# A change to a kernel

A Trainium2 kernel in raw Bass. Each change is traced through the code before it is run; then its result is given, and at the end why.

## The inputs

From the reference program:

~~~python
D_MODEL = 1024
BATCH = 1
SEQ = 1024
DEPTH = 1
N_ATTN_HEADS = 8
HEAD_DIM = 64
ATTN_WIDTH = N_ATTN_HEADS * HEAD_DIM
CONV_GROUPS = 8
CONV_WIDTH = 512
CONV_K = 3
D_FF = 4 * D_MODEL
PLE_DIM = 256
Q_BLOCK = 128
EPS = 1e-6
SPLIT_SIZES = (ATTN_WIDTH, ATTN_WIDTH, ATTN_WIDTH, CONV_WIDTH, CONV_WIDTH, CONV_WIDTH, D_MODEL, D_MODEL)
SPLIT_POINTS = tuple(int(v) for v in np.cumsum(SPLIT_SIZES)[:-1])
D_IN = sum(SPLIT_SIZES)
DEPTH_2 = 2
N_MEM = 256
BLOCK_Q = 128
MIX_WIDTH = D_MODEL
MEM_WIDTH = D_MODEL // 4
MAIN_WIDTH = MIX_WIDTH - MEM_WIDTH
MEM_HEADS = 4
MEM_DIM = MEM_WIDTH // MEM_HEADS
MLA_V = 64
MLA_HEADS = MAIN_WIDTH // MLA_V
MLA_NOPE = 64
MLA_ROPE = 32
MLA_QK = MLA_NOPE + MLA_ROPE
Q_LORA = 384
KV_LORA = 256
ROPE_THETA = 10000.0
MAX_POS_OFFSET = 4096
FOX_DIM = 64
FOX_HEADS = MAIN_WIDTH // FOX_DIM
N_A = (DEPTH_2 + 1) // 2
N_B = DEPTH_2 // 2
A_IN = Q_LORA + KV_LORA + MLA_ROPE + MEM_WIDTH + MIX_WIDTH
_drawn_inputs = setup_inputs
def setup_inputs(seed=0):
    out = dict(first_inputs(seed))
    for name, value in second_inputs(seed + 1).items():
        if name != "x":
            out[name + "_2"] = value
    return out
def setup_inputs(seed=0):
    import zlib
    import numpy as np
    out = dict(_drawn_inputs(seed))
    spreads = {}
    factors = {'g_ple': 8.0,
     'norm_pre_2': 5.145,
     'norm_post_2': 7.744,
     'mem_norm_2': 8.0,
     'q_norm_a_2': 8.0,
     'kv_norm_a_2': 8.0}
    for name, (base, spread) in spreads.items():
        noise = np.random.default_rng([zlib.crc32(name.encode()), seed]).standard_normal(out[name].shape)
        drawn = base * np.exp(spread * noise) if base else spread * noise
        out[name] = __import__('jax').numpy.asarray(drawn.astype(out[name].dtype))
    for name, factor in factors.items():
        out[name] = (out[name] * factor).astype(out[name].dtype)
    return out
~~~

## The kernel

This version passes the check below. Parts that the changes do not touch are left out, as marked.

~~~python
from contextlib import ExitStack
import numpy as np
import concourse.bass as bass
from concourse import mybir
F32 = mybir.dt.float32
F32R = mybir.dt.float32r
I32 = mybir.dt.int32
ALU = mybir.AluOpType
ACT = mybir.ActivationFunctionType
AX = mybir.AxisListType
P = 128
S = 1024
D = 1024
KT = D // P
HALF = 512
N_MEM = 256
EPS = 1e-6
SB_PAIRS = 4
# ... lines 19 to 22 left out
FOX_PAIRS = 6
MAIN_TILES = 6
# ... lines 25 to 29 left out
C_ID, C_ONE, C_TRI, C_REST = 0, 128, 256, 384
# ... lines 31 to 33 left out
C_EPS = 1552
N_CONST = 1554
V_PRE, V_POST, V_MLP, V_POSTMLP, V_PLE = 0, 8, 16, 24, 32
V_PRE2, V_POST2, V_MEM = 40, 56, 72
V_QN, V_KVN = 80, 83
# ... lines 39 to 46 left out
TOTAL_SLABS = sum(N_SLABS.values())
class Tally:
    def __init__(self):
        self.counts = {}
    def now(self, what):
        return self.counts.get(what if isinstance(what, str) else id(what), 0)
    def take(self, what, k=1):
        before = self.now(what)
        self.counts[what if isinstance(what, str) else id(what)] = before + k
        return before
    def next(self, what, k=1):
        return self.take(what, k) + k
def program(nc, wall, vecs, consts, xt, pt, memt, pos, spill_x, spill_o, spill_out, spill_gate, out):
# ... lines 60 to 62 left out
    def sem(name):
        return ctx.enter_context(nc.semaphore(name))
# ... lines 65 to 73 left out
    wh = sb("wh", [P, 2, KT, P], F32R)
    wl = sb("wl", [P, 2, KT, P], F32R)
    with nc.sbuf_tensor("xold_t", [P, KT, S], F32) as xold_t, nc.sbuf_tensor("z_t", [P, KT, S], F32) as z_t:
# ... lines 77 to 79 left out
                                      for n in ("qa2_h", "qa2_l", "ka2_h", "ka2_l"))
        va2_h, va2_l = (second.enter_context(nc.sbuf_tensor(n, [P, 8, 64], F32R)) for n in ("va2_h", "va2_l"))
# ... lines 82 to 88 stand in the diff
        with ExitStack() as s:
            if unit or extra:
                s.enter_context(nc.sbuf_tensor(name + "_below", [P, unit * UNIT // 4 + extra // 4], F32))
            t = s.enter_context(nc.sbuf_tensor(name, shape, dt))
        return t
    assert region + UNITS * UNIT <= nc.sbuf_usable_end, (region, nc.sbuf_usable_end)
    gate_t = z_t
    ident, ones = con[:, C_ID:C_ID + P], con[:, C_ONE:C_ONE + P]
    x_t = at(0, "x_t", [P, KT, S], F32)
    y_t = at(8, "y_t", [P, KT, S], F32)
    sq = [at(24 + i, f"sq{i}", [P, S], F32) for i in range(2)]
    diag = at(26, "diag", [P, S], F32)
    nt = [at(22 + i, f"nt{i}", [P, S], F32) for i in range(2)]
    pads = [(at(8 + 4 * i, f"qp_h{i}", [P, 2, S], F32R), at(10 + 4 * i, f"qp_l{i}", [P, 2, S], F32R)) for i in range(2)]
# ... lines 103 to 134 left out
    prob = [[at(16, "prob00", [P, S], F32), at(17, "prob01", [P, S], F32)],
            [at(22, "prob10", [P, S], F32), at(23, "prob11", [P, S], F32)]]
# ... lines 137 to 148 stand in the diff
    qf = at(19, "qf", [P, S], F32)
    ang = [at(26, "ang0", [P, S], F32), at(19, "ang1", [P, S], F32), at(18, "ang2", [P, S], F32)]
    posi = at(15, "posi", [P, S], I32)
    kf = [(at(4 + 2 * i, f"kf_h{i}", [P, S], F32R), at(5 + 2 * i, f"kf_l{i}", [P, S], F32R)) for i in range(2)]
    vf = [(at(18 + 2 * i, f"vf_h{i}", [P, 8, P], F32R), at(19 + 2 * i, f"vf_l{i}", [P, 8, P], F32R)) for i in range(2)]
    fvt = at(0, "fvt", [P, S], F32)
# ... lines 155 to 164 stand in the diff
    raw_in, out_in = [sem(f"raw_in{i}") for i in range(2)], [sem(f"out_in{i}") for i in range(4)]
    ot_out, spill_done, end_out = map(sem, ("ot_out", "spill_done", "end_out"))
    w_high, w_split, slab_begun, work_done = map(sem, ("w_high", "w_split", "slab_begun", "work_done"))
    work_free = [sem(f"work_free{i}") for i in range(2)]
    act_end, dve_end, act_chain, dve_chain = map(sem, ("act_end", "dve_end", "act_chain", "dve_chain"))
    const_ready = sem("const_ready")
    high_ready, tile_ready, tile_split = map(sem, ("high_ready", "tile_ready", "tile_split"))
    sq_ready, sq_used, rt_ready, diag_ready = map(sem, ("sq_ready", "sq_used", "rt_ready", "diag_ready"))
    nt_ready, nh_ready, norm_ready = map(sem, ("nt_ready", "nh_ready", "norm_ready"))
    upd_ready, final_ready = map(sem, ("upd_ready", "final_ready"))
    ln_ready, sp_ready, sph_ready, spl_ready = map(sem, ("ln_ready", "sp_ready", "sph_ready", "spl_ready"))
    tri_done, d_ready, pwh_ready, pwl_ready = map(sem, ("tri_done", "d_ready", "pwh_ready", "pwl_ready"))
    av_done, oh_ready, o_ready = map(sem, ("av_done", "oh_ready", "o_ready"))
    abs_ready, ea_ready, pw_ready, rest_done = map(sem, ("abs_ready", "ea_ready", "pw_ready", "rest_done"))
    z_done, z_free, piece_done, piece_free = map(sem, ("z_done", "z_free", "piece_done", "piece_free"))
    op_left, o_in = map(sem, ("op_left", "o_in"))
# ... lines 181 to 188 stand in the diff
        n = t.next("end")
        eng.wait_ge(act_end, n)
        eng.wait_ge(dve_end, n)
    SB_UNITS = []
    for pair in range(SB_PAIRS):
# ... lines 194 to 202 left out
        pair, u = divmod(step, NU // SB_PAIRS)
# ... lines 204 to 211 left out
    def attention_steps(heads, pieces):
        table, group = pieces
        steps = []
# ... lines 215 to 224 stand in the diff
        return [(0, min(keys, HALF))] + ([(HALF, keys)] if keys > HALF else [])
    @block.sync
    def _(sp):
        sp.dma_start(con[:], consts).then_inc(init_in, 16)
        sp.dma_start(vec[:], vecs).then_inc(init_in, 16)
        for k in range(KT):
            sp.dma_start(x_t[:, k, :], xt[k * P:(k + 1) * P, :]).then_inc(x_in[k], 16)
# ... lines 232 to 245 left out
    def _(pool):
# ... lines 247 to 259 left out
        if TOTAL_SLABS % 2:
            last = TOTAL_SLABS - 1
            split(0, (8 * last + 16, last, last + 1))
    @block.tensor
    def _(pe):
        t = Tally()
        def work():
            w = t.take("work")
            if w >= 2:
                pe.wait_ge(work_free[w % 2], w // 2)
            return w, w % 2
        def evacuated(w):
            pe.wait_ge(work_free[w % 2], w // 2 + 1)
        def slab():
            s = t.take("slab")
            pe.wait_ge(w_split, s + 1)
            t.fresh = True
            return s % 2
# ... lines 278 to 290 left out
        def product(ks, rh, rl, n=S, ready=None, sl=None):
            sl = slab() if sl is None else sl
            w, slot = work()
            proj(slot, sl, ks, rh, rl, n, ready)
            return w
        def transposes(src, n):
# ... lines 297 to 299 left out
            m.then_inc(work_done, 1)
            return w
        def square_sums(k, ktiles, n, bank=0):
            pe.wait_ge(sq_ready, t.next(sq_ready))
            if k == 0:
                pe.matmul(ob[:, bank, 0:8], zero_r[:, :].bitcast(F32), ones[:, 0:8], start=True, stop=True, skip_group_check=True)
            at_slot = t.take("sq") % 2
            for j in range(n // P):
                m = pe.matmul(ob[:, bank, j:j + 1], sq[at_slot][:, j * P:(j + 1) * P], ones[:, 0:1],
                              start=False, stop=True, skip_group_check=True)
# ... lines 310 to 320 stand in the diff
            norm_row(n)
# ... lines 322 to 327 left out
        def norm_tiles(ktiles):
            base = t.take(norm_ready, ktiles)
            return lambda i: pe.wait_ge(norm_ready, base + i + 1)
# ... lines 331 to 333 left out
        ready = norm_tiles(KT)
# ... lines 335 to 402 left out
        for piece in ("q", "k", "v", "vt"):
# ... lines 404 to 437 left out
        def from_split(ktiles):
            base = t.take(tile_split, ktiles)
            return lambda i: pe.wait_ge(tile_split, base + i + 1)
        ready = from_split(KT)
# ... lines 442 to 444 left out
        ready = norm_tiles(KT)
# ... lines 446 to 465 left out
        ready = from_split(2)
# ... lines 467 to 478 left out
        ready = norm_tiles(KT)
        for layer in range(2):
# ... lines 481 to 488 left out
        ready = norm_tiles(KT)
        def attend(heads, pieces, project, q_of, k_of, v_of, rows, keys_of, causal, bias=None):
# ... lines 491 to 524 left out
            def values(n, g, j):
# ... lines 526 to 531 left out
                last = j == keys_of(c) // 256 - 1
# ... lines 533 to 540 left out
            for now, before, piece, following in attention_steps(heads, pieces):
# ... lines 542 to 551 left out
                if piece:
                    project(piece, following)
                for j in range(groups):
                    values(before, turned[j], j)
# ... lines 556 to 588 stand in the diff
        state = {}
        def latent_piece(piece, h):
            if piece == "q":
                state["slab"] = slab()
# ... lines 593 to 598 left out
        for piece in ("q", "kv", "vt"):
# ... lines 600 to 605 left out
        ready = norm_tiles(KT)
        memory_attention(1, ready)
        product(range(KT), hh, hl)
        def fox_piece(piece, pair):
# ... lines 610 to 612 left out
            else:
                state[piece] = product(range(KT), hh, hl)
        for piece in ("q", "k", "v", "vt"):
            fox_piece(piece, 0)
# ... lines 617 to 623 stand in the diff
    ccol = lambda c, rows=slice(0, P): con[rows, c:c + 1]
    LO, HI = slice(0, 64), slice(64, P)
    @block.scalar
    def _(act):
        t = Tally()
        def work():
            w = t.take("work")
            act.wait_ge(work_done, w + 1)
            return w, w % 2
        def skip(n=1):
            t.take("work", n)
        def evacuated(w):
            act.wait_ge(work_free[w % 2], w // 2 + 1)
        def chain(ins):
            ins.then_inc(act_chain, 1)
            act.wait_ge(act_chain, t.next(act_chain))
        def copy(out_, in_, scale=1.0):
            return act.activation(out_, in_, ACT.Copy, scale=scale)
        def take_out(dst, func=ACT.Copy, n=S, **kw):
            w, slot = work()
            act.activation(dst, ps[:, slot, 0:n], func, **kw).then_inc(work_free[slot], 1)
            return w
        def square(src, n=S):
            i = t.take(sq_used)
            if i >= 2:
                act.wait_ge(sq_used, i - 1)
# ... lines 650 to 663 stand in the diff
            copy(dst, ps[:, slot, :]).then_inc(work_free[slot], 1)
        def norm_tiles(ktiles, n, dst):
            for k in range(ktiles):
                act.wait_ge(nt_ready, t.next(nt_ready))
                copy(dst[:, k, :], nt[k % 2][:, 0:n]).then_inc(nh_ready, 1)
        def updated():
            base = t.take(upd_ready, KT)
            return lambda i: act.wait_ge(upd_ready, base + i + 1)
        def q_pair(q):
            w, slot = work()
            copy(q[LO, 0, :], ps[LO, slot, :], SCALE_64)
            copy(q[HI, 1, :], ps[HI, slot, :], SCALE_64).then_inc(high_ready, 1)
# ... lines 676 to 690 left out
        for piece in ("q", "k", "v", "vt"):
            w, slot = work()
            sb_take(piece, 0, slot, work_free[slot])
        for step in range(NU + 4):
# ... lines 695 to 738 left out
            piece, _, tiles, pair, number = sb_piece(step)
# ... lines 740 to 751 left out
        base = t.take(tile_ready, KT)
        for m in range(KT):
            if base + m > 0:
                act.wait_ge(tile_ready, base + m)
# ... lines 756 to 758 left out
        act.wait_ge(work_done, t.now("work"))
        act.wait_ge(tile_ready, base + KT)
        act.dma_start(x_t[:, :, :], xt.rearrange("(k p) s -> p k s", p=P)).then_inc(xold_in, 16)
        for k in range(KT):
            copy(hh[:, k, :], mix_t[:, k, :]).then_inc(high_ready, 1)
# ... lines 764 to 770 stand in the diff
        for c in range(nch + 1):
            if c < nch:
                for j in range(2):
                    take_out(fr[:, :], ACT.Relu)
                    act.wait_ge(tile_ready, t.next(tile_ready))
                    copy(f_h[c % 2][:, j, :], ff[:, :]).then_inc(high_ready, 1)
# ... lines 777 to 781 left out
            elif c == nch:
                for m in range(KT):
                    w = t.take("work")
                    evacuated(w)
# ... lines 786 to 792 stand in the diff
        act.wait_ge(p_in, 16)
        for k in range(2):
            copy(p_h[:, k, :], p_t[:, k, :]).then_inc(high_ready, 1)
        for m in range(KT):
            take_out(y_t[:, m, :])
        base = t.take(tile_ready, KT)
        for m in range(KT):
            if m > 0:
                act.wait_ge(tile_ready, base + m)
# ... lines 802 to 805 left out
        spilled = [0]
# ... lines 807 to 815 left out
        for layer in range(2):
            for j in range(2):
                w, slot = work()
                copy(km_h[layer][:, j, :], ps[:, slot, 0:N_MEM]).then_inc(high_ready, 1)
            for j in range(2):
                take_out(mv[:, :], n=N_MEM)
                w, slot = work()
# ... lines 823 to 829 stand in the diff
                g = t.take("pt")
                act.wait_ge(pt_done, g + 1)
                copy(pt_h[g % 2][:, :], aux[:, g % 2, :]).then_inc(pth_ready, 1)
            for now, before, piece, following in attention_steps(heads, pieces):
                groups = keys_of(before % 4) // 256 if before is not None else 0
                for i in range(2):
                    if i < groups:
                        turned()
                    if now is not None:
                        keys = keys_of(now % 4)
                        w = t.take("work")
                        j = (2 * now + i) % 4
                        act.wait_ge(nm_ready, t.next(nm_ready))
                        act.activation(prob[now % 2][i][:, 0:keys], ps[:, w % 2, 0:keys], ACT.Exp, bias=nm[:, j:j + 1],
                                       scale=1.0, accum_out=rsum[:, j:j + 1]).then_inc(work_free[w % 2], 1)
                if piece:
                    project(piece, following)
                for _ in range(2, groups):
                    turned()
                if before is not None:
                    h, c = divmod(before, 4)
                    rows = (LO, HI)[h % 2]
                    o = t.take("oa")
                    act.wait_ge(oa_done, o + 1)
                    if c == 0 and h % 2 == 0:
                        if t.now(ot_out) > 0:
                            act.wait_ge(ot_out, t.now(ot_out))
                    copy(ot[rows, c * 256:(c + 1) * 256], ob[0:64, o % 2, 0:256]).then_inc(oa_taken, 1)
                    if c == 3 and h % 2 == 1:
# ... lines 859 to 940 stand in the diff
                copy(qf[LO, :], ps[LO, slot, :], SCALE_MLA).then_inc(qn_ready, 1)
                act.wait_ge(rope_ready, t.next(rope_ready))
                copy(qa[h % 2][0][:, :], qf[:, :]).then_inc(high_ready, 1)
            elif piece == "kv":
                w, slot = work()
                chain(copy(kvf[:, :], ps[:, slot, :]))
                copy(ka[h % 2][0][LO, :], kvf[LO, :]).then_inc(high_ready, 1)
            else:
                w, slot = work()
                copy(va[h % 2][0][:, :, :], ps[:, slot, :].rearrange("p (k f) -> p k f", k=8)[:, :, 64:P]).then_inc(high_ready, 1)
# ... lines 951 to 964 stand in the diff
        evacuated(w)
        chain(act.activation(fe[:, :], fx[:, :], ACT.Abs))
        chain(act.activation(fe[:, :], fe[:, :], ACT.Exp, scale=-1.0))
        act.activation(fe[:, :], fe[:, :], ACT.Ln, bias=ccol(C_ONE), scale=1.0).then_inc(ln_ready, 1)
        def fox_piece(piece, pair):
            if piece == "q":
                q_pair(pads[pair % 2][0])
            elif piece == "k":
                w, slot = work()
                copy(kf[pair % 2][0][:, :], ps[:, slot, :]).then_inc(high_ready, 1)
            elif piece == "v":
                take_out(fvt[:, :])
# ... lines 977 to 987 stand in the diff
        def work():
            w = t.take("work")
            dve.wait_ge(work_done, w + 1)
            return w, w % 2
        def skip(n=1):
            t.take("work", n)
        def evacuated(w):
            dve.wait_ge(work_free[w % 2], w // 2 + 1)
# ... lines 996 to 998 left out
        def chain(ins):
            dve.wait_ge(dve_chain, link(ins))
        def low(dst, src, hi):
            return dve.tensor_tensor(dst, src, hi.bitcast(F32), ALU.subtract)
# ... lines 1003 to 1042 stand in the diff
                i = dve.memset(q[LO, 1, :].bitcast(F32), 0.0)
            return i
        def q_pair(q_high, q_low):
            w, slot = work()
            dve.wait_ge(high_ready, t.next(high_ready))
            for h, rows in ((0, LO), (1, HI)):
                i = dve.scalar_tensor_tensor(out=q_low[rows, h, :], in0=ps[rows, slot, :], scalar=SCALE_64,
                                             in1=q_high[rows, h, :].bitcast(F32), op0=ALU.mult, op1=ALU.subtract)
            i.then_inc(work_free[slot], 1)
# ... lines 1052 to 1073 left out
        for piece in ("q", "k", "v", "vt"):
            w, slot = work()
            sb_take(piece, 0, slot, work_free[slot])
        for step in range(NU + 4):
# ... lines 1078 to 1124 left out
            piece, _, tiles, pair, number = sb_piece(step)
# ... lines 1126 to 1189 left out
        for m in range(KT):
# ... lines 1191 to 1193 left out
            dve.tensor_tensor(x_t[:, m, :], x_t[:, m, :], pg[:, :], ALU.add).then_inc(tile_ready, 1)
        barrier(dve, t, dve_end)
        norm(m_t, KT, N_MEM, V_MEM, m_h, m_l)
        for layer in range(2):
            for j in range(2):
                w, slot = work()
                low_out(km_l[layer][:, j, :], km_h[layer][:, j, :], ps[:, slot, 0:N_MEM], slot)
            for j in range(2):
                skip()
                w, slot = work()
# ... lines 1204 to 1210 stand in the diff
                i = (2 * n + qi) % 4
                dve.tensor_reduce(nm[:, i:i + 1], ps[:, slot, 0:keys_of(n % 4)], AX.X, ALU.max, negate=True).then_inc(nm_ready, 1)
                return w
            def normed(n, qi, w):
                i = (2 * n + qi) % 4
                evacuated(w)
                chain(dve.reciprocal(rinv[:, i:i + 1], rsum[:, i:i + 1]))
                p = prob[n % 2][qi][:, 0:keys_of(n % 4)]
                dve.tensor_scalar(p, p, rinv[:, i:i + 1], None, ALU.mult).then_inc(pn_ready, 1)
            def turned():
                g = t.take("pt")
                dve.wait_ge(pth_ready, t.next(pth_ready))
                low(pt_l[g % 2][:, :], aux[:, g % 2, :], pt_h[g % 2][:, :]).then_inc(ptl_ready, 1)
            def forget_terms(n):
                h, c = divmod(n, 4)
                dve.tensor_scalar(a_head[:, c * 256:(c + 1) * 256], a_base[:, c * 256:(c + 1) * 256], ccol(C_HEAD + h),
                                  None, ALU.mult).then_inc(ahead_ready, 1)
            if forget:
                forget_terms(0)
            for now, before, piece, following in attention_steps(heads, pieces):
                groups = keys_of(before % 4) // 256 if before is not None else 0
                ws = []
                for i in range(2):
                    if now is not None:
                        ws.append(maximum(now, i))
                    if i < groups:
                        turned()
                if forget and now is not None and now + 1 < 4 * heads:
                    forget_terms(now + 1)
                for i in range(2):
                    if now is not None:
                        normed(now, i, ws[i])
                    if i + 2 < groups and not piece:
                        turned()
                if piece:
# ... lines 1246 to 1265 stand in the diff
                low(y_l[:, m, :], g, y_h[:, m, :]).then_inc(tile_split, 1)
            skip(KT)
            dve.wait_ge(xold_in, 32 if gain == V_POST2 else 48)
            update(z_t, xold_t, x_t, gain, ready)
        def rope(slot, dst):
            chain(dve.tensor_tensor(dst[64:96, :], ps[64:96, slot, :], trig[64:96, :], ALU.mult))
            chain(dve.tensor_tensor(ps[64:96, slot, :], ps[96:P, slot, :], trig[96:P, :], ALU.mult))
# ... lines 1273 to 1279 stand in the diff
        chain(dve.tensor_copy(a0, posi[HI, :]))
        chain(dve.tensor_scalar(a1, a0, ccol(C_INV, HI), None, ALU.mult))
        chain(dve.tensor_scalar(a2, a1, 1.0 / (2 * np.pi), None, ALU.mult))
# ... lines 1283 to 1289 left out
        for c in (c1, c2, c3):
# ... lines 1291 to 1301 stand in the diff
        rope(slot, qf).then_inc(work_free[slot], 1)
        evacuated(w)
        dve.tensor_scalar(trig[HI, :], trig[HI, :], SCALE_MLA, None, ALU.mult)
        barrier(dve, t, dve_end)
        dve.wait_ge(high_ready, t.next(high_ready))
        for high, rest in ((ka_h, ka_l), (ka2_h, ka2_l)):
            low(rest[64:96, :], qf[64:96, :], high[64:96, :])
            last = low(rest[96:P, :], qf[64:96, :], high[64:96, :])
        chain(last)
        def latent_piece(piece, h):
            if piece == "q":
                w, slot = work()
                dve.wait_ge(qn_ready, t.next(qn_ready))
                dve.tensor_tensor(qf[HI, :], ps[HI, slot, :], trig[HI, :], ALU.mult).then_inc(rope_ready, 1)
                dve.wait_ge(high_ready, t.next(high_ready))
                low(qa[h % 2][1][:, :], qf[:, :], qa[h % 2][0][:, :]).then_inc(work_free[slot], 1)
# ... lines 1318 to 1323 left out
                        ps[:, slot, :].rearrange("p (k f) -> p k f", k=8)[:, :, 64:P], slot)
# ... lines 1325 to 1335 stand in the diff
        chain(dve.scalar_tensor_tensor(out=fe[:, :], in0=fx[:, :], scalar=0.0, in1=fe[:, :], op0=ALU.min, op1=ALU.subtract))
        chain(dve.tensor_tensor_scan(out=fx[:, :], data0=fone[:, :], data1=fe[:, :], initial=0.0, op0=ALU.mult, op1=ALU.add))
        chain(dve.tensor_copy(b_all[:, :], fx[:, :]))
        chain(dve.tensor_copy(a_base[0:32, :], b_all[0:32, :].bitcast(F32)))
# ... lines 1340 to 1354 left out
                        ps[:, slot, :].rearrange("p (k f) -> p k f", k=8), slot)
# ... lines 1356 to 1362 stand in the diff
    return w.reshape(k, P, m, P).transpose(2, 1, 0, 3)
def padded(w, cols):
    full = np.zeros((w.shape[0], P), np.float32)
    for at, a, b in cols:
        full[:, at:at + b - a] = w[:, a:b]
    return full
def weight_stream(w_in, w_attn_out, w_conv_out, w_o, w_up, w_down, w_ple_gate, w_ple_proj, w_mem_kv,
                  w_out, w_in_a, w_q_up_a, w_kv_up_a, w_in_b):
    slabs = []
    win = tiles_of(w_in)
    for pair in range(SB_PAIRS):
# ... lines 1374 to 1390 left out
    for layer in range(2):
# ... lines 1392 to 1394 left out
    slabs += list(tiles_of(padded(w_in_a, [(64, 640, 672), (96, 656, 672), (112, 640, 656)])))
    for h in range(MLA_HEADS):
        q = tiles_of(padded(w_q_up_a, [(0, 96 * h, 96 * h + 96), (96, 96 * h + 80, 96 * h + 96), (112, 96 * h + 64, 96 * h + 80)]))[0]
# ... lines 1398 to 1409 stand in the diff
    v = np.zeros((P, N_VEC), np.float32)
    for at, g in gains:
# ... lines 1412 to 1420 left out
    before = i[:, None] < i[None, :]
# ... lines 1422 to 1440 left out
def kernel(**inputs):
# ... lines 1442 to 1459 left out
    args = [nc.dram_tensor(n, v.shape, mybir.dt.from_np(v.dtype), kind="ExternalInput").ap() for n, v in arrays.items()]
    args.append(nc.dram_tensor("spill_x", [P, KT, S], F32).ap())
    args.append(nc.dram_tensor("spill_o", [SB_PAIRS, P, 2, S], F32).ap())
    args.append(nc.dram_tensor("spill_out", [KT, P, S], F32).ap())
    args.append(nc.dram_tensor("spill_gate", [KT, P, S], F32).ap())
    args.append(nc.dram_tensor("out_t", [D, S], F32, kind="ExternalOutput").ap())
# ... lines 1466 to 1468 left out
~~~

## The check

Each version is built for the chip and then run in the instruction-level simulator with its race detector on. The run must end, and the outputs must be finite and agree with the reference within bounds. A version can fail by a data race, a semaphore race, a deadlock, NaN or inf, wrong values, a read of memory that it has not written, or a refusal by the build. The simulator fills memory that was never written with NaN and refuses most reads of bytes that still belong to an earlier tile.

## Change 1, to the kernel above

~~~diff
--- before.py
+++ after.py
@@ -82,7 +82,7 @@
     hh = sb("hh", [P, KT, S], F32R)
     hl = sb("hl", [P, KT, S], F32R)
     small = sb("small", [P, 64], F32)
-    rt, rs = small[:, 0:8], small[:, 8:16]
+    rt, rs = (small[:, 0:8], small[:, 32:40]), small[:, 8:16]
     mx, nm, rsum, rinv = (small[:, a:a + 4] for a in (16, 20, 24, 28))
     region = nc.sbuf_base
     def at(unit, name, shape, dt, extra=0):
@@ -137,12 +137,12 @@
     pt_h = [at(24 + i, f"pt_h{i}", [P, HALF], F32R) for i in range(2)]
     pt_l = [at(24 + i, f"pt_l{i}", [P, HALF], F32R, 2048) for i in range(2)]
     ot = at(26, "ot", [P, S], F32)
-    cq_h, cq_l = at(0, "cq_h", [P, 3, S], F32R), at(3, "cq_l", [P, 3, S], F32R)
-    ckv_h, ckv_l = at(6, "ckv_h", [P, 2, S], F32R), at(13, "ckv_l", [P, 2, S], F32R)
-    cq_t, ckv_t = at(8, "cq_t", [P, 3, S], F32), at(11, "ckv_t", [P, 2, S], F32)
-    qa_h, qa_l = at(8, "qa_h", [P, S], F32R), at(9, "qa_l", [P, S], F32R)
-    ka_h, ka_l = at(10, "ka_h", [P, S], F32R), at(11, "ka_l", [P, S], F32R)
-    kvf = at(12, "kvf", [P, S], F32)
+    cq_t, ckv_t = at(3, "cq_t", [P, 3, S], F32), at(6, "ckv_t", [P, 2, S], F32)
+    cq_h, cq_l = at(0, "cq_h", [P, 3, S], F32R), at(8, "cq_l", [P, 3, S], F32R)
+    ckv_h, ckv_l = at(11, "ckv_h", [P, 2, S], F32R), at(13, "ckv_l", [P, 2, S], F32R)
+    qa_h, qa_l = at(3, "qa_h", [P, S], F32R), at(4, "qa_l", [P, S], F32R)
+    ka_h, ka_l = at(5, "ka_h", [P, S], F32R), at(6, "ka_l", [P, S], F32R)
+    kvf = at(7, "kvf", [P, S], F32)
     va_h, va_l = at(15, "va_h", [P, 8, 64], F32R), at(15, "va_l", [P, 8, 64], F32R, 2048)
     qa, ka, va = ((qa_h, qa_l), (qa2_h, qa2_l)), ((ka_h, ka_l), (ka2_h, ka2_l)), ((va_h, va_l), (va2_h, va2_l))
     trig = at(18, "trig", [P, S], F32)
@@ -155,10 +155,11 @@
     a_base, a_head, b_all = at(1, "a_base", [P, S], F32), at(2, "a_head", [P, S], F32R), at(3, "b_all", [P, S], F32R)
     fx, fe, fone = at(4, "fx", [P, S], F32), at(5, "fe", [P, S], F32), at(6, "fone", [P, S], F32)
     y_h, y_l = at(0, "y_h", [P, KT, S], F32R), at(8, "y_l", [P, KT, S], F32R)
-    gt = [at(16 + i, f"gt{i}", [P, S], F32) for i in range(2)]
+    gt = [at(1 + i, f"gt{i}", [P, S], F32) for i in range(2)]
     go = [at(22 + i, f"go{i}", [P, S], F32) for i in range(4)]
     ps = ctx.enter_context(nc.psum_tensor("ps", [P, 2, S], F32))
     aux = ctx.enter_context(nc.psum_tensor("aux", [P, 2, HALF], F32))
+    row = aux[:, :, :].rearrange("p a b -> p (a b)")
     ob = ctx.enter_context(nc.psum_tensor("ob", [P, 2, HALF], F32))
     init_in, p_in, m_in, pos_in, xold_in = map(sem, ("init_in", "p_in", "m_in", "pos_in", "xold_in"))
     x_in = [sem(f"x_in{k}") for k in range(KT)]
@@ -181,8 +182,10 @@
     nm_ready, p_ready, pn_ready, pt_done = map(sem, ("nm_ready", "p_ready", "pn_ready", "pt_done"))
     pth_ready, ptl_ready, oa_done, oa_taken = map(sem, ("pth_ready", "ptl_ready", "oa_done", "oa_taken"))
     table_ready, sin_ready, qn_ready, rope_ready = map(sem, ("table_ready", "sin_ready", "qn_ready", "rope_ready"))
+    row_done = sem("row_done")
     ahead_ready, fox_ready = map(sem, ("ahead_ready", "fox_ready"))
     gate_out, gate_in = [sem(f"gate_out{i}") for i in range(2)], sem("gate_in")
+    silu_ready = sem("silu_ready")
     block = ctx.enter_context(nc.Block())
     def barrier(eng, t, me):
         eng.drain().then_inc(me, 1)
@@ -215,10 +218,14 @@
         for n in range(4 * heads + 1):
             h, c = divmod(n, 4)
             following = h // group + 1
-            piece = table.get((h % group, c)) if following * group < heads else None
+            if group == heads:
+                piece = table.get(n)
+            else:
+                piece = table.get((h % group, c)) if following * group < heads else None
             steps.append((n if n < 4 * heads else None, n - 1 if n > 0 else None, piece, following))
         return steps
-    MEMORY = ({(1, 0): "q"}, 2)
+    MEMORY = ({i + 2: piece for i, piece in enumerate(["cq0", "cq1", "cq2", "ckv0", "ckv1"] + [f"gate{m}" for m in range(5)])}, 4), \
+             ({i + 2: f"gate{i}" for i in range(KT)}, 4)
     LATENT = ({(0, 0): "q", (0, 1): "kv", (0, 2): "vt"}, 1)
     FOX = ({(0, 0): "q", (0, 1): "k", (1, 0): "v", (1, 1): "vt"}, 2)
     def widths(keys):
@@ -310,11 +317,10 @@
             m.then_inc(sq_used, 1)
         def norm_row(n):
             pe.wait_ge(diag_ready, t.next(diag_ready))
-            w, slot = work()
             for a in range(0, n, HALF):
                 b = min(a + HALF, n)
-                m = pe.matmul(ps[:, slot, a:b], ones, diag[:, a:b], start=True, stop=True)
-            m.then_inc(work_done, 1)
+                m = pe.matmul(row[:, a:b], ones, diag[:, a:b], start=True, stop=True)
+            m.then_inc(row_done, 1)
         def norm_stats(ktiles, n):
             for k in range(ktiles):
                 square_sums(k, ktiles, n)
@@ -556,33 +562,44 @@
                     if j + 2 < groups:
                         turned.append(turn(before, j + 2))
         def memory_attention(layer, ready):
-            product(range(KT), hh, hl, ready=ready)
-            attend(4, MEMORY, lambda piece, pair: product(range(KT), hh, hl),
+            product_pair(ready)
+            attend(4, MEMORY[layer], lambda piece, group: product(range(KT), hh, hl),
                    lambda h: [q[:, h % 2, :] for q in pads[h // 2]], lambda h: (km_h[layer][:, h // 2, :], km_l[layer][:, h // 2, :]),
                    lambda h, kb: (vm_h[layer][:, kb, h * 64:h * 64 + 64], vm_l[layer][:, kb, h * 64:h * 64 + 64]),
                    P, lambda c: N_MEM, False)
-        def gates():
-            for m in range(KT):
-                product(range(KT), hh, hl)
+        def product_pair(ready):
+            sls, slots = [], []
+            for k in range(KT):
+                if ready:
+                    ready(k)
+                for i in range(2):
+                    if k == 0:
+                        sls.append(slab())
+                        slots.append(work()[1])
+                    for j, (lw, r) in enumerate(((wh, hh), (wh, hl), (wl, hh))):
+                        for a in range(0, S, HALF):
+                            m = pe.matmul(ps[:, slots[i], a:a + HALF], lw[:, sls[i], k, :], r[:, k, a:a + HALF],
+                                          start=(k == 0 and j == 0), stop=(k == KT - 1 and j == 2))
+                            if j == a == 0 and k == (0, KT - 1)[i]:
+                                m.then_inc(slab_begun, 1)
+                    if k == KT - 1:
+                        m.then_inc(work_done, 1)
+            t.fresh = False
         def output():
             ready = from_split(KT)
             with_sums(lambda m: product(range(KT), y_h, y_l, ready=ready if m == 0 else None))
             norm_row(S)
         memory_attention(0, ready)
-        for j in range(5):
+        for m in range(5, KT):
             product(range(KT), hh, hl)
-            if j in (1, 2, 3):
-                square_sums(j - 1, 3, S, 0)
-            elif j == 4:
-                square_sums(0, 2, S, 1)
-        for m in range(KT):
-            product(range(KT), hh, hl)
-            if m == 0:
-                square_sums(1, 2, S, 1)
-            elif m == 3:
+            if m == 5:
+                for k in range(3):
+                    square_sums(k, 3, S, 0)
+                for k in range(2):
+                    square_sums(k, 2, S, 1)
                 norm_row(S)
                 readyq = norm_tiles(3)
-            elif m == 5:
+            elif m == 6:
                 norm_row(S)
                 readykv = norm_tiles(2)
         product(range(KT), hh, hl)
@@ -617,7 +634,6 @@
         attend(2 * FOX_PAIRS, FOX, fox_piece, lambda h: [q[:, h % 2, :] for q in pads[h // 2 % 2]], lambda h: kf[h // 2 % 2],
                lambda h, kb: [v[:, kb, h % 2 * 64:h % 2 * 64 + 64] for v in vf[h // 2 % 2]],
                P, lambda c: (c + 1) * 256, True, (a_head, b_all))
-        gates()
         output()
         assert t.now("slab") == TOTAL_SLABS, (t.now("slab"), TOTAL_SLABS)
     vcol = lambda c, rows=slice(0, P): vec[rows, c:c + 1]
@@ -650,14 +666,13 @@
             act.activation(sq[i % 2][:, 0:n], src, ACT.Square).then_inc(sq_ready, 1)
         def roots(n, d, bank=0, after=0):
             act.wait_ge(sq_used, t.now(sq_used) - after)
-            act.activation(rt[:, 0:n // P], ob[:, bank, 0:n // P], ACT.Sqrt, bias=ccol(C_EPS), scale=1.0 / d).then_inc(rt_ready, 1)
+            act.activation(rt[bank][:, 0:n // P], ob[:, bank, 0:n // P], ACT.Sqrt, bias=ccol(C_EPS), scale=1.0 / d).then_inc(rt_ready, 1)
         def norm_stats(src, ktiles, n, d, ready=None):
             for k in range(ktiles):
                 if ready:
                     ready(k)
                 square(src[:, k, :], n)
             roots(n, d)
-            skip()
         def take_out_with_square(dst):
             w, slot = work()
             square(ps[:, slot, :])
@@ -764,7 +779,6 @@
         for m in range(KT):
             take_out_with_square(y_t[:, m, :])
         roots(S, D)
-        skip()
         norm_stats(x_t, KT, S, D, updated())
         norm_tiles(KT, S, hh)
         nch = FF // FF_CHUNK
@@ -786,7 +800,6 @@
                     square(y_t[:, m, :])
         act.dma_start(p_t[:, :, :], pt.rearrange("(k p) s -> p k s", p=P)).then_inc(p_in, 16)
         roots(S, D)
-        skip()
         norm_stats(x_t, KT, S, D, updated())
         norm_tiles(KT, S, hh)
         barrier(act, t, act_end)
@@ -823,7 +836,6 @@
                 copy(vm_h[layer][:, :, j * P:(j + 1) * P], ps[:, slot, 0:N_MEM].rearrange("p (k f) -> p k f", k=2)).then_inc(high_ready, 1)
         barrier(act, t, act_end)
         roots(S, D, 1)
-        skip()
         norm_tiles(KT, S, hh)
         def attend(heads, pieces, project, keys_of, tile_of):
             def turned():
@@ -859,82 +871,75 @@
                         act.wait_ge(oa_taken, t.now("oa"))
                         act.dma_start(spill_out[tile_of(h // 2)], ot[:, :]).then_inc(ot_out, 16)
                         t.take(ot_out, 16)
-        def memory_attention():
+        def memory_attention(layer):
+            def piece_out(piece, group):
+                if piece.startswith("cq"):
+                    take_out(cq_t[:, int(piece[2:]), :])
+                elif piece.startswith("ckv"):
+                    take_out(ckv_t[:, int(piece[3:]), :])
+                else:
+                    gate_to_dram(int(piece[4:]))
             q_pair(pads[0][0])
-            attend(4, MEMORY, lambda piece, pair: q_pair(pads[pair][0]), lambda c: N_MEM, lambda pair: MAIN_TILES + pair)
+            q_pair(pads[1][0])
+            attend(4, MEMORY[layer], piece_out, lambda c: N_MEM, lambda pair: MAIN_TILES + pair)
         def gate_to_dram(m):
-            if m >= 2:
-                act.wait_ge(gate_out[m % 2], 16 * (m // 2))
-            w = take_out(gt[m % 2][:, :], ACT.Silu)
+            i = t.take("gates")
+            if i >= 2:
+                act.wait_ge(gate_out[i % 2], 16 * (i // 2))
+            w = take_out(gt[i % 2][:, :])
             evacuated(w)
-            act.dma_start(spill_gate[m], gt[m % 2][:, :]).then_inc(gate_out[m % 2], 16)
-        def gates_and_output(gates_here):
+            act.dma_start(spill_gate[m], gt[i % 2][:, :]).then_inc(gate_out[i % 2], 16)
+        def gates_from_dram():
+            for i in range(2):
+                act.wait_ge(gate_out[i], 8 * t.now("gates"))
+            act.dma_start(gate_t[:, :, :], spill_gate.rearrange("k p s -> p k s")).then_inc(gate_in, 16)
+        def gates_and_output():
             barrier(act, t, act_end)
-            if t.now(ot_out) > 0:
-                act.wait_ge(ot_out, t.now(ot_out))
+            act.wait_ge(ot_out, t.now(ot_out))
             base, n_out = t.take(tile_ready, KT), t.take(out_in, KT) // 4
             def fetch(m):
                 act.dma_start(go[m % 4][:, :], spill_out[m]).then_inc(out_in[m % 4], 16)
             for m in range(4):
                 fetch(m)
-            if gates_here:
-                for m in range(KT):
-                    if m > 0:
-                        act.wait_ge(tile_ready, base + m)
-                    last = take_out(gt[m % 2][:, :], ACT.Silu)
-                    if m > 0:
-                        copy(y_h[:, m - 1, :], gt[(m - 1) % 2][:, :]).then_inc(high_ready, 1)
-                        if m + 3 < KT:
-                            fetch(m + 3)
-                act.wait_ge(tile_ready, base + KT)
-                copy(y_h[:, KT - 1, :], gt[(KT - 1) % 2][:, :]).then_inc(high_ready, 1)
-                act.wait_ge(work_done, last + 1)
-            else:
-                for m in range(KT):
-                    act.wait_ge(tile_ready, base + m + 1)
-                    if m + 4 < KT:
-                        fetch(m + 4)
-                    copy(y_h[:, m, :], gate_t[:, m, :]).then_inc(high_ready, 1)
             act.wait_ge(spill_done, spilled[0])
             act.dma_start(xold_t[:, :, :], spill_x).then_inc(xold_in, 16)
+            act.wait_ge(gate_in, 16 * (n_out // 2 + 1))
+            for m in range(KT + 1):
+                if m < KT:
+                    act.activation(gate_t[:, m, :], gate_t[:, m, :], ACT.Silu).then_inc(silu_ready, 1)
+                if m > 0:
+                    act.wait_ge(tile_ready, base + m)
+                    if m + 3 < KT:
+                        fetch(m + 3)
+                    copy(y_h[:, m - 1, :], gate_t[:, m - 1, :]).then_inc(high_ready, 1)
             for m in range(KT):
                 take_out_with_square(z_t[:, m, :])
             roots(S, D)
-            skip()
+        act.wait_ge(spill_done, spilled[0])
         barrier(act, t, act_end)
-        memory_attention()
+        memory_attention(0)
         barrier(act, t, act_end)
         act.dma_start(posi[HI, :], pos.partition_broadcast(64)).then_inc(pos_in, 16)
-        for j in range(3):
-            take_out_with_square(cq_t[:, j, :])
-        for j in range(2):
-            take_out_with_square(ckv_t[:, j, :])
-        for m in range(KT):
-            gate_to_dram(m)
-            if m == 2:
-                roots(S, 384, 0)
-            elif m == 3:
-                skip()
-                norm_tiles(3, S, cq_h)
-            elif m == 4:
-                roots(S, 256, 1)
-            elif m == 5:
-                skip()
-                norm_tiles(2, S, ckv_h)
+        gate_to_dram(5)
+        for k in range(3):
+            square(cq_t[:, k, :])
+        roots(S, 384, 0)
+        for k in range(2):
+            square(ckv_t[:, k, :])
+        roots(S, 256, 1)
+        norm_tiles(3, S, cq_h)
+        gate_to_dram(6)
+        norm_tiles(2, S, ckv_h)
+        gate_to_dram(7)
         skip()
         act.wait_ge(table_ready, 1)
         act.activation(trig[HI, :], ang[1][HI, :], ACT.Sin).then_inc(sin_ready, 1)
-        if t.now(ot_out) > 0:
-            act.wait_ge(ot_out, t.now(ot_out))
-        act.wait_ge(spill_done, spilled[0])
         barrier(act, t, act_end)
         for high in (ka_h, ka2_h):
             copy(high[64:96, :], qf[64:96, :])
             last = copy(high[96:P, :], qf[64:96, :])
         last.then_inc(high_ready, 1)
-        for i in range(2):
-            act.wait_ge(gate_out[i], 16 * KT // 2)
-        act.dma_start(gate_t[:, :, :], spill_gate.rearrange("k p s -> p k s")).then_inc(gate_in, 16)
+        gates_from_dram()
         def latent_piece(piece, h):
             if piece == "q":
                 w, slot = work()
@@ -951,14 +956,14 @@
         for piece in ("q", "kv", "vt"):
             latent_piece(piece, 0)
         attend(MLA_HEADS, LATENT, latent_piece, lambda c: (c + 1) * 256, lambda pair: pair)
-        gates_and_output(False)
+        gates_and_output()
         ready = updated()
         norm_stats(x_t, KT, S, D, ready)
         spill()
         norm_tiles(KT, S, hh)
         barrier(act, t, act_end)
         act.wait_ge(spill_done, spilled[0])
-        memory_attention()
+        memory_attention(1)
         w, slot = work()
         act.preload_act_table_set("natural_log_exp_and_others")
         act.activation(fx[:, :], ps[:, slot, :], ACT.Identity, bias=vcol(V_BF)).then_inc(work_free[slot], 1)
@@ -977,11 +982,13 @@
             else:
                 w, slot = work()
                 copy(vf[pair % 2][0][:, :, :], ps[:, slot, :].rearrange("p (k f) -> p k f", k=8)).then_inc(high_ready, 1)
+                if pair == FOX_PAIRS - 1:
+                    gates_from_dram()
         act.wait_ge(fox_ready, 1)
         for piece in ("q", "k", "v", "vt"):
             fox_piece(piece, 0)
         attend(2 * FOX_PAIRS, FOX, fox_piece, lambda c: (c + 1) * 256, lambda pair: pair)
-        gates_and_output(True)
+        gates_and_output()
     @block.vector
     def _(dve):
         t = Tally()
@@ -1003,40 +1010,38 @@
         def low_out(dst, hi, slot_src, slot):
             dve.wait_ge(high_ready, t.next(high_ready))
             low(dst, slot_src, hi).then_inc(work_free[slot], 1)
-        def norm_row(n):
+        def norm_row(n, bank=0):
             dve.wait_ge(rt_ready, t.next(rt_ready))
-            chain(dve.reciprocal(rs[:, 0:n // P], rt[:, 0:n // P]))
+            chain(dve.reciprocal(rs[:, 0:n // P], rt[bank][:, 0:n // P]))
             for j in range(n // P):
                 i = dve.tensor_scalar(diag[:, j * P:(j + 1) * P], ident, rs[:, j:j + 1], None, ALU.mult)
             i.then_inc(diag_ready, 1)
-            return work()
-        def norm_tiles(src, ktiles, n, gain, hi, lo, slot):
+            dve.wait_ge(row_done, t.next(row_done))
+        def norm_tiles(src, ktiles, n, gain, hi, lo):
             base = t.take(norm_ready, ktiles)
             for k in range(ktiles + 1):
                 if k < ktiles:
                     if k >= 2:
                         dve.wait_ge(norm_ready, base + k - 1)
                     dve.scalar_tensor_tensor(out=nt[k % 2][:, 0:n], in0=src[:, k, :], scalar=vcol(gain + k),
-                                                 in1=ps[:, slot, 0:n], op0=ALU.mult, op1=ALU.mult).then_inc(nt_ready, 1)
+                                                 in1=row[:, 0:n], op0=ALU.mult, op1=ALU.mult).then_inc(nt_ready, 1)
                 if k > 0:
                     dve.wait_ge(nh_ready, t.next(nh_ready))
                     low(lo[:, k - 1, :], nt[(k - 1) % 2][:, 0:n], hi[:, k - 1, :]).then_inc(norm_ready, 1)
-            dve.drain().then_inc(work_free[slot], 1)
-        def norm(src, ktiles, n, gain, hi, lo):
-            w, slot = norm_row(n)
-            norm_tiles(src, ktiles, n, gain, hi, lo, slot)
+        def norm(src, ktiles, n, gain, hi, lo, bank=0):
+            norm_row(n, bank)
+            norm_tiles(src, ktiles, n, gain, hi, lo)
         def update(ysrc, xsrc, dst, gain, ready=upd_ready):
-            w, slot = norm_row(S)
+            norm_row(S)
             before = None
             for k in range(KT + 1):
                 if k < KT:
                     now = link(dve.scalar_tensor_tensor(out=ysrc[:, k, :], in0=ysrc[:, k, :], scalar=vcol(gain + k),
-                                                        in1=ps[:, slot, :], op0=ALU.mult, op1=ALU.mult))
+                                                        in1=row[:, :], op0=ALU.mult, op1=ALU.mult))
                 if k > 0:
                     dve.wait_ge(dve_chain, before)
                     dve.tensor_tensor(dst[:, k - 1, :], xsrc[:, k - 1, :], ysrc[:, k - 1, :], ALU.add).then_inc(ready, 1)
                 before = now
-            dve.drain().then_inc(work_free[slot], 1)
         def zero_pads(pads):
             for q in pads:
                 dve.memset(q[HI, 0, :].bitcast(F32), 0.0)
@@ -1204,7 +1209,7 @@
                 low_out(vm_l[layer][:, :, j * P:(j + 1) * P], vm_h[layer][:, :, j * P:(j + 1) * P],
                         ps[:, slot, 0:N_MEM].rearrange("p (k f) -> p k f", k=2), slot)
         barrier(dve, t, dve_end)
-        norm(x_t, KT, S, V_PRE2, hh, hl)
+        norm(x_t, KT, S, V_PRE2, hh, hl, 1)
         def attend(heads, pieces, project, keys_of, forget=False):
             def maximum(n, qi):
                 w, slot = work()
@@ -1246,20 +1251,16 @@
                     project(piece, following)
                     for _ in range(2, groups):
                         turned()
-        def memory_attention():
+        def memory_attention(layer):
             q_pair(*pads[0])
-            attend(4, MEMORY, lambda piece, pair: q_pair(*pads[pair]), lambda c: N_MEM)
-        def gates_and_output(gain, ready, gates_here):
+            q_pair(*pads[1])
+            attend(4, MEMORY[layer], lambda piece, group: skip(), lambda c: N_MEM)
+        def gates_and_output(gain, ready):
             barrier(dve, t, dve_end)
             n_out = t.take("out_use", KT) // 4
-            if not gates_here:
-                dve.wait_ge(gate_in, 16)
             for m in range(KT):
                 g = gate_t[:, m, :]
-                if gates_here:
-                    w = t.take("work")
-                    evacuated(w)
-                    g = gt[m % 2][:, :]
+                dve.wait_ge(silu_ready, t.next(silu_ready))
                 dve.wait_ge(out_in[m % 4], 16 * (n_out + m // 4 + 1))
                 dve.tensor_tensor(g, g, go[m % 4][:, :], ALU.mult).then_inc(tile_ready, 1)
                 dve.wait_ge(high_ready, t.next(high_ready))
@@ -1273,7 +1274,7 @@
             return dve.tensor_tensor(dst[64:96, :], ps[64:96, slot, :], dst[64:96, :], ALU.add)
         barrier(dve, t, dve_end)
         zero_pads(pads[0] + pads[1])
-        memory_attention()
+        memory_attention(0)
         barrier(dve, t, dve_end)
         dve.wait_ge(pos_in, 16)
         a0, a1, a2 = (a[HI, :] for a in ang)
@@ -1291,11 +1292,11 @@
             chain(dve.scalar_tensor_tensor(out=a1, in0=a2, scalar=-c, in1=a1, op0=ALU.mult, op1=ALU.add))
         chain(dve.tensor_scalar(a1, a1, ccol(C_SHIFT, HI), None, ALU.add))
         dve.tensor_scalar(a1, a1, 3.1415925, -3.1415925, ALU.min, ALU.max).then_inc(table_ready, 1)
-        skip(5 + 4)
+        skip()
         norm(cq_t, 3, S, V_QN, cq_h, cq_l)
-        skip(2)
-        norm(ckv_t, 2, S, V_KVN, ckv_h, ckv_l)
-        skip(2)
+        skip()
+        norm(ckv_t, 2, S, V_KVN, ckv_h, ckv_l, 1)
+        skip()
         dve.wait_ge(sin_ready, t.next(sin_ready))
         chain(dve.tensor_scalar(trig[96:P, :], trig[96:P, :], ccol(C_SIGN, slice(96, P)), None, ALU.mult))
         w, slot = work()
@@ -1325,11 +1326,11 @@
         for piece in ("q", "kv", "vt"):
             latent_piece(piece, 0)
         attend(MLA_HEADS, LATENT, latent_piece, lambda c: (c + 1) * 256)
-        gates_and_output(V_POST2, upd_ready, False)
+        gates_and_output(V_POST2, upd_ready)
         norm(x_t, KT, S, V_PRE2 + 8, hh, hl)
         barrier(dve, t, dve_end)
         zero_pads(pads[0] + pads[1])
-        memory_attention()
+        memory_attention(1)
         w = t.take("work")
         chain(dve.memset(fone[:, :], 1.0))
         dve.wait_ge(ln_ready, NU + 1)
@@ -1356,7 +1357,7 @@
         for piece in ("q", "k", "v", "vt"):
             fox_piece(piece, 0)
         attend(2 * FOX_PAIRS, FOX, fox_piece, lambda c: (c + 1) * 256, forget=True)
-        gates_and_output(V_POST2 + 8, final_ready, True)
+        gates_and_output(V_POST2 + 8, final_ready)
     ctx.close()
 def tiles_of(w):
     k, m = w.shape[0] // P, w.shape[1] // P
@@ -1398,12 +1399,12 @@
         kv = tiles_of(w_kv_up_a[:, P * h:P * (h + 1)])[0]
         slabs.append(np.concatenate([q, kv, np.zeros((P, 3, P), np.float32)], 1))
     slabs += list(tiles_of(w_out[0]))
-    slabs += list(tiles_of(w_in_b[:, 2316:2572]))
+    slabs += list(tiles_of(w_in_b[:, 2316:2572])) + list(tiles_of(w_in_b[:, 2572:3596]))
     slabs += list(tiles_of(padded(w_in_b, [(32 * q, 2304, 2316) for q in range(4)])))
     qkv = tiles_of(w_in_b[:, 0:2304])
     for pair in range(FOX_PAIRS):
         slabs += [qkv[6 * i + pair] for i in range(3)]
-    slabs += list(tiles_of(w_in_b[:, 2572:3596])) + list(tiles_of(w_out[1]))
+    slabs += list(tiles_of(w_out[1]))
     assert len(slabs) == TOTAL_SLABS
     return np.ascontiguousarray(np.stack(slabs))
 def vectors(gains, b_gate, w_conv, b_f):
~~~

### Trace

1. Hunks in order.
 - `rt` becomes two slices of `small`, 0:8 and 32:40.
 - The latent tiles move: `cq_t` to units 3-5, `ckv_t` to 6-7, `cq_l` to 8-10, `ckv_h` to 11-12; `cq_h` stays at 0. `qa_h/qa_l/ka_h/ka_l/kvf` move to 3-7.
 - `gt` moves from units 16,17 to 1,2. `row` views both `aux` banks. `row_done` and `silu_ready` are new.
 - `attention_steps` gains a table keyed by step when `group == heads`; `MEMORY` becomes one table per layer.
 - PE: `norm_row` writes `row` instead of a work slot; `product_pair` is new; `gates()` goes; gate products move into the memory attention.
 - ACT: the `skip()`s after `roots` go; `gate_to_dram` stores raw gates; `gates_from_dram` is new; Silu moves to `gates_and_output`; two `ot_out`/`spill_done` waits move or go.
 - DVE: the norm reads `row`; skips are recounted; `gates_and_output` waits on `silu_ready`.
 - Host: the layer-1 gate slabs move before the fox slabs.

2. `rt`: does 32:40 collide? `mx, nm, rsum, rinv` cover 16 to 32 and `small` has 64 columns, so the named slices are disjoint. `roots(S, D, 1)` pairs with `norm(x_t, ..., hl, 1)`, and `roots(S, 256, 1)` with `norm(ckv_t, ..., ckv_l, 1)`. Banks match.

3. `row` in `aux`: can PE overwrite transposes still being read? PE waits `diag_ready`, which DVE raises after its own reads of `aux` and after `rt_ready`. ACT raises `rt_ready` after the barrier that drains its `aux` copies. In the other direction, `product_pair` calls `ready(k)` for all eight tiles, so every read of `row` ends before attention transposes. Each `nt` read of `row` ends before its `nt_ready`, so the second latent `norm_row` is also held. The bank users are ordered.

4. Work counts between the latent norms. PE issues gate 5, the five sums, row, gate 6, row, gate 7, then one product. ACT takes gate 5, gate 6 and gate 7, then `skip()`. DVE does skip, norm, skip, norm, skip, then `work()`. Four each. ACT's `norm_tiles(3)` needs DVE's `nt_ready`, which needs `row_done`, which PE issues before product 6. No cycle appears here.

5. `product_pair`: `sls` and `slots` are taken at k=0 for both products. `slab_begun` fires for i=0 at k=0 and for i=1 at k=7, each once. `work_done` fires twice at k=7, in order. PSUM groups use two slots of separate banks. The two `q_pair` calls on ACT and DVE match.

6. Step tables, layer 0: n=2..6 are `cq0..ckv1`, and n=7..11 are `gate0..gate4`. `x_t` (units 0-7) is overwritten by `cq_t`, `ckv_t` and `gt`. The added `act.wait_ge(spill_done, spilled[0])` before the barrier covers the spill, and the barrier covers DVE's reads of `x_t`.

7. Unit size: `x_t` is `[P, KT, S]` F32, 32 KiB per partition, and `y_t` begins at unit 8, so a unit fits 4 KiB, as `diag`, `nt` and `sq` confirm. Hence `cq_h = at(0, [P, 3, S])` is units 0, 1, 2. And `gt = [at(1 + i, ...)]` is units 1 and 2. So `gt[0]` is the bytes of `cq_h[:, 1, :]` and `gt[1]` those of `cq_h[:, 2, :]`. Are they live at once?

8. Run the ACT sequence after `memory_attention(0)`. The "gates" tally is 5 on entry, gates 0-4 having used i=0..4.
 - `gate_to_dram(5)`: i=5, slot 1. It waits `gate_out[1] >= 32` (i=1 and i=3 done), copies PSUM to `gt[1]` (unit 2), then starts `act.dma_start(spill_gate[5], gt[1])`, which reads unit 2 and increments `gate_out[1]` to 48.
 - Squares and two `roots` follow, then `norm_tiles(3, S, cq_h)`. At k=2 ACT runs `copy(dst[:, 2, :], nt[0])`, a write of unit 2. The waits between are `sq_used` and `nt_ready` only. None is `gate_out[1] >= 48`.
 - `gate_to_dram(6)`: i=6, slot 0. It waits `gate_out[0] >= 48` and writes `gt[0]`, unit 1, over the finished `cq_h[:, 1, :]`.
 - `gate_to_dram(7)`: i=7, slot 1, waits `gate_out[1] >= 48`, too late for the earlier copy, and writes unit 2 over `cq_h[:, 2, :]`.

9. Does another path order the gate 5 store before the copy into unit 2? The Trainium skill's DMA page says the order an author has is the completion semaphore. The `posi` DMA was issued before gate 5, so DVE's `pos_in` wait says nothing about gate 5's DMA. No later ACT-queue DMA completes before k=2. The DMA read of `gt[1]` and the ACT write of `cq_h[:, 2, :]` are unordered: a data race.

10. A second unordered pair: DVE's `low(lo[:, 1, :], nt[1], hi[:, 1, :])` reads unit 1, and its only signal is `norm_ready`, which ACT does not await before `gate_to_dram(6)`. DVE issues that read after the k=2 `nt_ready`, so ACT can finish its k=2 copy and pass on to gate 6 with no wait on the read. Product 6 on PE does not wait on `norm_ready` either, in the printed lines.

11. Even with lucky timing, the latent q pieces multiply `cq_h`, whose chunks 1 and 2 would then hold raw gates 6 and 7. All twelve MLA heads would get wrong queries. The values are finite, so on a chip the result would be wrong rather than NaN.

12. Layer 1: `a_head` is at unit 2 as well. Gate 7 (i=15) is stored from `gt[1]` at n=9, and `gate_out` is next awaited in `gates_from_dram`, at the last fox pair. `forget_terms(0)` writes `a_head` at the start of the fox attention, with no printed wait on that store; DVE lines 1340-1354 are left out. This is another likely race, met later.

13. Final gates: `gates_from_dram` waits `8 * t.now("gates")`, 64 for the first layer and 128 for the second, 4 and 8 stores of 16 per slot. `gate_in` thresholds are 16 and 32 as `n_out` goes 0 to 2 (`KT // 4` per layer). ACT's Silu signals `silu_ready` per tile and DVE multiplies in place. The copy to `y_h` follows `tile_ready`. These agree.

14. Weighing: the overlap of `gt` with `cq_h` follows from the printed offsets on every schedule. Its first effect is the unordered write of unit 2 against the gate 5 store, which the race detector should report before any output is compared. The forecast is a data race.

Verdict before the run: it fails with a data race (chance of passing: 3 in 100).

### Result

The version failed with a data race.

~~~text
RaceCondition: Single-core race (core 0)
WRITE(cq_h) without proper synchronization with prior op READ(gt1) that updates gate_out1 to 48, but this WRITE only waited on gate_out1 >= 32. The prior op is SDMA packets on HWDGE queue of Activation (qActDynamicHW) engines 0,1,2,3,4,5,6,7,8,9,10,11,12,13,14,15 (#18 on engine 0).
Prior Instruction I-19437 : ACT DMACopy wait:S[work_free0]>=145 out=[dt.float32@spill_gate_set+655360:[[1024, 128], [1, 1024]]] in=[dt.float32@gt1_set:[[1024, 128], [1, 1024]]] queue=qActDynamicHW mode=Copy oob_is_err=True cce_op=AluOpType.bypass single_packet=False ant_dge_precooked=True  update:S[gate_out1]+=16
Current Instruction I-19457 : ACT Activation wait:S[nt_ready]>=43 out=[dt.float32r@cq_h_set+2048:[[3072, 128], [1, 1024]]] in=[dt.float32@nt0_set:[[1024, 128], [1, 1024]], 0, 1, 0] func=ActivationFunctionType.Copy  update:S[nh_ready]++1
~~~

## Trying a fix

Step 8 found this pair: gate 5's store reads gt1 in unit 2 and raises gate_out1 to 48, while the k=2 write of cq_h (offset 2048) has waited only on >= 32. Separate staging for gates 5 to 7 and waits on the earlier stores, before unit 1 or 2 is reused, are required.

~~~diff
--- before.py
+++ after.py
@@ -157,4 +157,5 @@
     y_h, y_l = at(0, "y_h", [P, KT, S], F32R), at(8, "y_l", [P, KT, S], F32R)
     gt = [at(1 + i, f"gt{i}", [P, S], F32) for i in range(2)]
+    gt_late = [at(16 + i, f"gt_late{i}", [P, S], F32) for i in range(2)]
     go = [at(22 + i, f"go{i}", [P, S], F32) for i in range(4)]
     ps = ctx.enter_context(nc.psum_tensor("ps", [P, 2, S], F32))
@@ -883,11 +884,13 @@
             q_pair(pads[1][0])
             attend(4, MEMORY[layer], piece_out, lambda c: N_MEM, lambda pair: MAIN_TILES + pair)
-        def gate_to_dram(m):
+            for i in range(2):
+                act.wait_ge(gate_out[i], 16 * ((t.now("gates") + 1 - i) // 2))
+        def gate_to_dram(m, tiles=gt):
             i = t.take("gates")
             if i >= 2:
                 act.wait_ge(gate_out[i % 2], 16 * (i // 2))
-            w = take_out(gt[i % 2][:, :])
+            w = take_out(tiles[i % 2][:, :])
             evacuated(w)
-            act.dma_start(spill_gate[m], gt[i % 2][:, :]).then_inc(gate_out[i % 2], 16)
+            act.dma_start(spill_gate[m], tiles[i % 2][:, :]).then_inc(gate_out[i % 2], 16)
         def gates_from_dram():
             for i in range(2):
@@ -921,5 +924,5 @@
         barrier(act, t, act_end)
         act.dma_start(posi[HI, :], pos.partition_broadcast(64)).then_inc(pos_in, 16)
-        gate_to_dram(5)
+        gate_to_dram(5, gt_late)
         for k in range(3):
             square(cq_t[:, k, :])
@@ -929,7 +932,7 @@
         roots(S, 256, 1)
         norm_tiles(3, S, cq_h)
-        gate_to_dram(6)
+        gate_to_dram(6, gt_late)
         norm_tiles(2, S, ckv_h)
-        gate_to_dram(7)
+        gate_to_dram(7, gt_late)
         skip()
         act.wait_ge(table_ready, 1)
~~~

Units 16 and 17 held the original `gt` in this phase and serve `prob` only during attention; `gates_from_dram` waits for their stores before MLA writes `prob` again. The new waits are 48 and 32 in layer 0 and 128 and 128 in layer 1, each matching issued stores, so no deadlock follows. In layer 1 they precede `ln_ready`, hence `a_base` and `a_head`. The remaining risk is a fault of the large change in a left-out line. Chance of passing: 77 in 100.

The patched version passed the check.

The pass confirms that the reported race is gone; the version was not run on a chip. The patch cures it: gates 5 to 7 no longer share bytes with `cq_h`. The waits for 48 and 128 also cover gate 4's store and the layer 1 stores from units 1 and 2, though no run tested them alone. In layer 0 the wait for 32 repeats what gate 5 waits for anyway, and gate 4's read was likely ordered without the wait for 48, so calling the waits required was too strong for layer 0.

## Why change 1 failed

The deciding rule is from the Trainium skill's DMA page: a DMA's completion semaphore is what orders a later access against it. Before the change `gt` stood at units 16 and 17, apart from `cq_h`, so the normalised tiles could be written while a gate store was still reading.

A chip has no other order for gate 5's pair, so that gate could be spilled corrupted. By the code, gates 6 and 7 would also overwrite `cq_h` chunks 1 and 2 on any schedule (not run).

The trace in hindsight. The forecast was right. Step 8 decided it, and its wait, count and unit are those of the message.

Step 8 left out gate 4: its store from `gt[0]` takes `gate_out[0]` to 48, awaited only at gate 6, after the k=1 copy into unit 1. Likely that read was ordered through the later `posi` DMA and `pos_in`, since within one ring a later write follows an earlier read; the message does not say.

Step 7 inferred the unit size from the printed offsets of `x_t` and `y_t`, as the line that sets `UNIT` is left out; the message confirms the overlap. Steps 10 and 11 are not run, step 11 leaning on unprinted latent reads; `gt_late` removes both. Step 12's `a_head` race is not run either. In the patched version ACT waits for 128 on both `gate_out` semaphores at the end of `memory_attention(1)`, before the `ln_ready` that DVE awaits, which covers `a_base` too.

To carry over. When a staging tile for DMA stores is moved onto another tile's units, look for a wait on the store's completion semaphore, or for another order such as a wait on a later DMA whose writes follow the store's reads in every ring that the store used, before the first write of the new neighbour. Include the last stores of the loop, which no later reuse of the slot awaits. Check also that the staging tile is not written while the neighbour's data are still to be read, since no wait on the store cures that.
